# A change to a kernel

A Trainium2 kernel in raw Bass. Each change is traced through the code before it is run; then its result is given, and at the end why.

## The inputs

From the reference program:

~~~python
D_MODEL = 1024
BATCH = 1
SEQ = 512
DEPTH = 2
N_MIXERS = 2
HEAD_DIM = 64
V_DIM = 2 * HEAD_DIM
N_HEADS = D_MODEL // V_DIM
QK_WIDTH = N_HEADS * 2 * HEAD_DIM
V_WIDTH = N_HEADS * V_DIM
ROT_DIM = HEAD_DIM // 4
ROPE_THETA = 500000.0
Q_BLOCK = 128
CONV_WIDTH = 3
CONV_DIM = D_MODEL
D_FF = 4 * D_MODEL
EPS = 1e-6
N_ATTN = (DEPTH + 1) // 2
N_CONV = DEPTH // 2
N_A_LAYERS = DEPTH // 2
N_B_LAYERS = DEPTH - N_A_LAYERS
DN_ALPHA = (2 * DEPTH) ** 0.25
DN_BETA = (8 * DEPTH) ** -0.25
SSD_EXPAND = 2
SSD_D_INNER = SSD_EXPAND * D_MODEL
SSD_HEAD_DIM = 64
SSD_N_HEADS = SSD_D_INNER // SSD_HEAD_DIM
SSD_N_GROUPS = 8
SSD_HEADS_PER_GROUP = SSD_N_HEADS // SSD_N_GROUPS
SSD_D_STATE = 128
SSD_CONV = 4
SSD_CHUNK = 128
SSD_GN = SSD_N_GROUPS * SSD_D_STATE
SSD_CONV_DIM = SSD_D_INNER + 2 * SSD_GN
SSD_IN_DIM = 2 * SSD_D_INNER + 2 * SSD_GN + SSD_N_HEADS
SSD_DT_MIN = 0.001
SSD_DT_MAX = 0.1
MLA_N_HEADS = D_MODEL // 128
MLA_Q_RANK = 384
MLA_KV_RANK = 256
MLA_NOPE = 128
def setup_inputs(seed=0):
    out = dict(first_inputs(seed))
    for name, value in second_inputs(seed + 1).items():
        if name != "x":
            out[name + "_2"] = value
    return out
def setup_inputs(seed=0):
    import zlib
    import numpy as np
    out = dict(_drawn_inputs(seed))
    spreads = {}
    factors = {'attn_lambda_q2': 8.0,
     'norm_mlp_post': 3.092,
     'ssd_conv_b_2': 8.0,
     'ssd_D_2': 8.0,
     'ssd_norm_g_2': 8.0,
     'kv_norm_g_2': 8.0,
     'kv_up_k_2': 3.083,
     'q_down_proj_2': 2.676,
     'q_norm_g_2': 8.0,
     'q_up_proj_2': 2.731,
     'ffn_conv_b_2': 6.678}
    for name, (base, spread) in spreads.items():
        noise = np.random.default_rng([zlib.crc32(name.encode()), seed]).standard_normal(out[name].shape)
        drawn = base * np.exp(spread * noise) if base else spread * noise
        out[name] = __import__('jax').numpy.asarray(drawn.astype(out[name].dtype))
    for name, factor in factors.items():
        out[name] = (out[name] * factor).astype(out[name].dtype)
    return out
~~~

## The kernel

This version passes the check below. Parts that the changes do not touch are left out, as marked.

~~~python
import math
from contextlib import ExitStack, contextmanager
import numpy as np
import concourse.bass as bass
from concourse import mybir
F32 = mybir.dt.float32
F32R = mybir.dt.float32r
I32 = mybir.dt.int32
ACT = mybir.ActivationFunctionType
ALU = mybir.AluOpType
AX_X = mybir.AxisListType.X
P = 128
T = 512
TB = T // P
D = 1024
DT_ = D // P
HEADS = 8
NEG = -float(2 ** 100)
SEED = 8
RING = 6
LEAD = 4
TABLES = RING - 1
SLAB = 1024
HALF_ROT = 8
# ... lines 25 to 32 left out
SSD_H = 32
# ... lines 34 to 38 left out
MLA_NOPE, MLA_ROPE = 128, 64
# ... lines 40 to 44 left out
TRI_W = (512, 512, 256)
def vector_columns():
    at, n = {}, 0
# ... lines 48 to 51 left out
        at[name] = n
# ... lines 53 to 55 left out
    at, n = {}, 0
    for name, k in (("ident", P), ("ones", P), ("rot", P), ("rot2", P), ("mask", P), ("sel", SSD_H),
                    ("cos", T), ("sin", T)):
        at[name] = n
# ... lines 60 to 63 left out
        self.name, self.iters, self.slabs, self.ring = name, iters, slabs, ring
        self.first = None
    def at(self, pos, i):
        return self.first + len(self.slabs) * i + pos
# ... lines 68 to 70 left out
class Slab:
    def __init__(self, slot, k, width, source, use, freed):
        self.slot, self.k, self.width, self.source, self.use, self.freed = slot, k, width, source, use, freed
def loop(eng, n, start=0):
    return range(start, n)
SECTIONS = ("attention", "mlp 0", "conv", "mlp 1", "ssd", "ffn 0", "mla", "ffn 1")
def program(nc, a, out, sections=SECTIONS):
    ctx = ExitStack()
    V, NV = vector_columns()
    C, NC = constant_columns()
    def sb(name, shape, dt=F32):
        return ctx.enter_context(nc.sbuf_tensor(name, shape, dt))
    xT = sb("xT", [P, DT_, T])
    acc = sb("acc", [P, DT_, T])
    stg_offset = -(-nc.sbuf_base // 32) * 32
    stg = sb("stg", [P, RING, SLAB])
    wl = nc.alloc_sbuf_tensor_at("wl", [P, RING, SLAB], F32R, offset=stg_offset)
    wh = sb("wh", [P, RING, SLAB], F32R)
    hh = sb("hh", [P, DT_, T], F32R)
    hl = sb("hl", [P, DT_, T], F32R)
    bf_offset = -(-nc.sbuf_base // 32) * 32 + 10 * 4 * T
    bh = sb("bh", [P, 16, T], F32R)
    bf = nc.alloc_sbuf_tensor_at("bf", [P, 5, T], F32, offset=bf_offset)
    bl = sb("bl", [P, 16, T], F32R)
# ... lines 95 to 101 stand in the diff
    sm = sb("sm", [P, 64])
    fac = sb("fac", [P, 12])
    ln = sb("ln", [P, 16])
    ps = ctx.enter_context(nc.psum_tensor("ps", [P, 8, T], F32))
    ident, ones = con[:, C["ident"]:C["ident"] + P], con[:, C["ones"]:C["ones"] + P]
    rot, rot2 = con[:, C["rot"]:C["rot"] + P], con[:, C["rot2"]:C["rot2"] + P]
# ... lines 108 to 111 left out
    mx, nm, den, inv = sm[:, 16:24], sm[:, 24:32], sm[:, 32:40], sm[:, 40:48]
# ... lines 113 to 118 left out
    def new(name):
        return ctx.enter_context(nc.semaphore(name))
    class s:
        landed = [new(f"landed{k}") for k in range(RING)]
        hi_done = new("hi_done")
        lo_done = new("lo_done")
# ... lines 125 to 142 left out
        const_in = new("const_in")
# ... lines 144 to 184 left out
        v_hi = new("v_hi")
# ... lines 186 to 238 left out
        kvq_copied = new("kvq_copied")
        kvq_norm = new("kvq_norm")
        kvq_hi = new("kvq_hi")
        kvq_lo = new("kvq_lo")
        m_lo = new("m_lo")
# ... lines 244 to 249 left out
        m_raw = new("m_raw")
        m_rot = new("m_rot")
# ... lines 252 to 254 left out
        m_hi = new("m_hi")
        m_rope = new("m_rope")
# ... lines 257 to 262 stand in the diff
        tab_done = new("tab_done")
        kr_rot = new("kr_rot")
        kr_done = new("kr_done")
        kr_zero = new("kr_zero")
    def v(name, j=0):
        if isinstance(j, int):
            return vec[:, V[name] + j:V[name] + j + 1]
        return vec[:, bass.ds(j + V[name], 1)]
# ... lines 271 to 274 left out
    def columns(w, col, width, k0, k):
        sl = slice(col, col + width) if isinstance(col, int) else bass.ds(col, width)
        return w[k0 * P:(k0 + k) * P, sl].rearrange("(k p) c -> p k c", p=P)
# ... lines 278 to 280 left out
    def stage(name, iters, slabs, ring=RING):
        stream.append(Stage(name, iters, slabs, ring))
        return stream[-1]
    def square_stage(name, w, m_tiles, per, kparts, col0=0, krow0=0):
        slabs = []
# ... lines 286 to 292 left out
    for section in sections:
# ... lines 294 to 309 left out
        elif section.startswith("ffn"):
            layer = int(section[-1])
            for half, tiles in enumerate(FFN_HALVES):
                t0 = half * FFN_HALVES[0]
                st_ffn[layer, half] = (
                    stage("gated up", tiles // 2, [
                        (DT_, P, lambda i, n=n, t0=t0, layer=layer: columns(
                            a["ffn_up_2"][layer], (2 * i + (n // 2 + n % 2 * FFN_T + t0)) * P, P, 0, DT_))
                        for n in range(4)]),
                    square_stage("gated down", a["ffn_down_2"][layer], DT_, 2, (tiles // 2, tiles // 2), krow0=t0))
# ... lines 320 to 333 stand in the diff
            st_dt = stage("step sizes", 1, [(DT_, SSD_H, lambda i: columns(
                w_in, 2 * SSD_INNER + 2 * GROUPS * SSD_STATE, SSD_H, 0, DT_))], TABLES)
# ... lines 336 to 339 left out
            for half in range(2):
                st_ssd.append((
# ... lines 342 to 346 left out
    slabs = []
    last_in, uses = [None] * RING, [0] * RING
    tables_read = None
    for st in stream:
        st.first = len(slabs)
        if st.name == "ssd out":
            tables_read = st.first
        for i in range(st.iters):
            for k, width, source in st.slabs:
                slot = min(range(st.ring), key=lambda x: -1 if last_in[x] is None else last_in[x])
# ... lines 357 to 378 stand in the diff
        def lo(self, pool, end):
            while self.lo_next < min(end, len(slabs)):
                slab = slabs[self.lo_next]
                pool.wait_ge(s.hi_done, self.lo_next + 1)
                w = slice(0, slab.k * slab.width)
                pool.tensor_tensor(wl[:, slab.slot, w], stg[:, slab.slot, w], wh[:, slab.slot, w].bitcast(F32),
                                   ALU.subtract).then_inc(s.lo_done, 1)
                self.lo_next += 1
    split = Split()
    def lead(st):
        return LEAD - RING + st.ring
    def hi_after(act, st, pos, i):
        split.hi(act, st.at(pos, i) + 1 + lead(st))
    def lo_after(pool, st, pos, i):
        split.lo(pool, st.at(pos, i) + 1 + lead(st))
    def lo_stage(pool, st):
        split.lo(pool, st.end + lead(st))
    def wait_product(eng, st, pos, i):
        eng.wait_ge(s.multiplied, st.at(pos, i) + 1)
    def product(pe, po, lh, ll, rh, rl, start, stop):
        pe.matmul(po, lh, rh, start=start, stop=False)
        pe.matmul(po, lh, rl, start=False, stop=False)
        return pe.matmul(po, ll, rh, start=False, stop=stop)
    def multiply(pe, st, pos, i, po, xh, xl, x0, col0=0, m=P, first=True, last=True, signal=True, ready=None):
        slab = slabs[st.at(pos, i)]
        slot, k, width = slab.slot, slab.k, slab.width
        pe.wait_ge(s.lo_done, st.at(pos, i) + 1)
        for j in range(k):
            if ready:
                ready(j)
            c = j * width + col0
            end = product(pe, po, wh[:, slot, c:c + m], wl[:, slot, c:c + m], xh[:, x0 + j, :], xl[:, x0 + j, :],
                          first and j == 0, last and j == k - 1)
        if signal:
            end.then_inc(s.multiplied, 1)
    def multiply_together(pe, st, parts, i, h):
        for pos, _ in parts:
            pe.wait_ge(s.lo_done, st.at(pos, i) + 1)
# ... lines 417 to 430 left out
        def __init__(self, st, xh, xl, parts, ready, kind, gather=None, from_parts=False, tail=0):
# ... lines 432 to 573 left out
            def low(n):
                lo_after(pool, self.st, (n % self.tiles + 1) * self.parts - 1, n // self.tiles)
# ... lines 576 to 593 left out
        def evict(self, dve, n, po, cols=slice(0, T)):
# ... lines 595 to 649 left out
        ahead, more, sums = 4, 2, False
# ... lines 651 to 691 left out
        def __init__(self, n, width, eps, bank, bank_in=7):
# ... lines 693 to 870 left out
        def number(self, half, n):
            return half * len(self.tail) + n - self.tail[0]
# ... lines 873 to 1007 left out
        def low(self, eng, half, j):
            cols = half_columns(half)
            eng.wait_ge(s.h_hi, self.then.h + half * DT_ + j + 1)
            eng.tensor_tensor(hl[:, j, cols], self.source(j)[:, cols], hh[:, j, cols].bitcast(F32),
                              ALU.subtract).then_inc(s.h_lo, 1)
# ... lines 1013 to 1049 left out
        def source(self, j):
            return acc[:, j, :] if self.then.gain else xT[:, j, :]
# ... lines 1052 to 1122 left out
        def source(self, j):
            return xT[:, j, :]
# ... lines 1125 to 1131 left out
        def low(self, eng, half, j):
            self.done(eng, j, half)
            super().low(eng, half, j)
# ... lines 1135 to 1168 left out
        for kt in (0, 1, 3, 2):
# ... lines 1170 to 1175 left out
    class DiffAttention:
        V_, K_, A_ = 8, 10, 11
        Q_ = (9, 14)
        cos, sin = cb[:, 0, :], cb[:, 1, :]
# ... lines 1180 to 1212 left out
        def turn(self, pe, h):
            for c in range(2):
                pe.wait_ge(s.raw_done, 3 * h + c + 1)
                pe.matmul(ps[:, 5 + c, :], rot, tmp[:, c, :], start=True, stop=True).then_inc(s.rot_done, 1)
# ... lines 1217 to 1271 left out
        def raw(self, act, h, c, more=True):
            wait_product(act, self.st, c, h)
            act.activation(tmp[:, c, :], ps[:, 5 + c, :], ACT.Copy).then_inc(s.raw_done, 1)
            if more:
                hi_after(act, self.st, c, h)
# ... lines 1277 to 1292 left out
        def v_hi(self, act, h):
            act.wait_ge(s.vt_done, h + 1)
            act.wait_ge(s.cross_rstd, 1)
            for b in range(TB):
                k = slice(b * P, (b + 1) * P)
                act.activation(bh[:, self.V_, k], ps[:, 7, k], ACT.Copy, scale=rstd4[:, b:b + 1]).then_inc(s.v_hi, 1)
# ... lines 1299 to 1367 left out
        def rope(self, dve, h, c):
            dve.wait_ge(s.rot_done, 2 * h + c + 1)
            dve.tensor_tensor(tmp[:, 3 + c, :], ps[:, 5 + c, :], self.sin, ALU.mult).then_inc(s.rope_done, 1)
            dve.tensor_tensor(tmp[:, c, :], tmp[:, c, :], self.cos, ALU.mult).then_inc(s.rope_done, 1)
            dve.wait_ge(s.rope_done, 6 * h + 3 * c + 2)
            dve.tensor_tensor(tmp[:, c, :], tmp[:, c, :], tmp[:, 3 + c, :], ALU.add).then_inc(s.rope_done, 1)
# ... lines 1374 to 1388 left out
        def v_low(self, dve, h):
            dve.wait_ge(s.v_hi, TB * h + TB)
            for b in range(TB):
                k = slice(b * P, (b + 1) * P)
                dve.scalar_tensor_tensor(bl[:, self.V_, k], ps[:, 7, k], rstd4[:, b:b + 1],
                                         bh[:, self.V_, k].bitcast(F32), ALU.mult, ALU.subtract).then_inc(s.v_lo, 1)
# ... lines 1395 to 1403 left out
            def body(h, before):
                self.softmax(dve, h)
                if before:
                    self.out_lo(dve, h - 1)
                self.probs_lo(dve, h)
                self.rope(dve, h + 1, 0)
                self.rope(dve, h + 1, 1)
                self.qk_lo(dve, h + 1)
                self.out_norm(dve, h)
                self.out_scaled(dve, h)
                self.v_low(dve, h + 1)
# ... lines 1415 to 1434 left out
    class ShortConv:
# ... lines 1436 to 1452 left out
        ahead, more, sums = 4, 2, True
# ... lines 1454 to 1470 left out
        def vector(self, dve):
            self.h.red.vector(dve)
            dve.wait_ge(s.conv_factor, 2)
            for i in loop(dve, 4):
                for u in range(2):
# ... lines 1476 to 1494 left out
                    dve.tensor_tensor(tile(bl, 2 * i + u), t0, tile(bh, 2 * i + u).bitcast(F32),
                                      ALU.subtract).then_inc(s.hid_lo, 1)
# ... lines 1497 to 1499 left out
    class GatedUp:
# ... lines 1501 to 1507 left out
        ahead, more, sums = 4, 2, False
        first = 4
        def head(self, pe):
            pe.wait_ge(s.conv_read, SEED + self.before)
# ... lines 1512 to 1514 left out
        def tensor(self, pe):
            for i in loop(pe, self.st.iters, int(self.fresh)):
                for t in range(4):
                    pe.wait_ge(s.conv_read, 4 * i + (SEED + self.before + t - 3))
                    multiply(pe, self.st, t, i, ps[:, t, :], hh, hl, 0)
        def scalar(self, act):
            for i in loop(act, self.st.iters):
                for u in range(2):
                    act.wait_ge(s.hid_lo, 2 * i + (self.hid + u - 1))
                    for n in range(2):
                        wait_product(act, self.st, 2 * u + n, i)
                        act.activation(tmp[:, 3 * u + n, :], ps[:, 2 * u + n, :], ACT.Identity,
                                       bias=v("ffn_b", 2 * i + (self.b0 + n * FFN_T + u)),
                                       scale=self.taps(n, 2, i, u)).then_inc(s.ffn_scaled, 1)
                        hi_after(act, self.st, 2 * u + n, i)
                    act.wait_ge(s.conv_read, 4 * i + (SEED + self.before + 2 * u + 1))
                    act.activation(tmp[:, 3 * u + 2, :], tmp[:, 3 * u, :], ACT.Tanh, scale=0.5).then_inc(s.ffn_gate, 1)
                    act.wait_ge(s.ffn_hidden, 2 * i + (self.n + u + 1))
                    act.activation(tile(bh, 2 * i + u), tmp[:, 3 * u + 1, :], ACT.Copy).then_inc(s.hid_hi, 1)
        def vector(self, dve):
            for i in loop(dve, self.st.iters):
                for u in range(2):
# ... lines 1537 to 1544 left out
                    gate, value, th = (tmp[:, 3 * u + n, :] for n in range(3))
# ... lines 1546 to 1548 left out
                    dve.scalar_tensor_tensor(value, gate, 0.5, value, ALU.mult, ALU.mult).then_inc(s.ffn_hidden, 1)
                    dve.wait_ge(s.hid_hi, 2 * i + (self.hid + u + 1))
                    dve.tensor_tensor(tile(bl, 2 * i + u), value, tile(bh, 2 * i + u).bitcast(F32),
                                      ALU.subtract).then_inc(s.hid_lo, 1)
# ... lines 1553 to 1559 stand in the diff
            self.st, self.h = st, h
            self.kv = Reduction(2, KV_RANK, EPS, 6)
            self.q = Reduction(3, Q_RANK, EPS, 6)
        def tensor(self, pe):
# ... lines 1564 to 1576 stand in the diff
                act.wait_ge(s.kvq_copied, j + 1)
                self.kv.square(act, j, acc[:, j, :])
# ... lines 1579 to 1585 stand in the diff
            wait_product(act, self.st, 5, 0)
# ... lines 1587 to 1596 stand in the diff
            def link(instruction):
# ... lines 1598 to 1608 stand in the diff
                link(dve.scalar_tensor_tensor(r, k, -TWO_PI[1], r, ALU.mult, ALU.add))
                link(dve.scalar_tensor_tensor(r, k, -TWO_PI[2], r, ALU.mult, ALU.add))
                link(dve.tensor_scalar(r, r, 0.5 * math.pi * fn, PI_DOWN, ALU.add, ALU.min))
# ... lines 1612 to 1626 stand in the diff
                red.ready(dve)
                for j in range(count):
# ... lines 1629 to 1631 left out
                    at += 1
            for n, (t, put) in enumerate(zip(self.TILES, self.PUT)):
# ... lines 1634 to 1672 stand in the diff
                q, po = slice(b * P, n), ps[:, bank, off:off + n]
# ... lines 1674 to 1719 stand in the diff
            for n, b in enumerate((3, 2, 0, 1)):
                act.wait_ge(s.m_negmax, 4 * h + MAXED[b])
                bank, off = self.WHERE[b]
                w = (b + 1) * P
# ... lines 1724 to 1772 stand in the diff
                bank, off = self.WHERE[b]
                dve.wait_ge(s.m_scores, 4 * h + self.SCORED[b])
                dve.reduce_max(mx[:, n:n + 1], ps[:, bank, off:off + (b + 1) * P], axis=AX_X).then_inc(s.m_max, 1)
                dve.wait_ge(s.m_max, 4 * h + n + 1)
                dve.tensor_scalar(nm[:, n:n + 1], mx[:, n:n + 1], -self.scale, None, ALU.mult).then_inc(s.m_negmax, 1)
            for n, b in enumerate((3, 2, 0, 1)):
                r = slice(POFF[b], POFF[b] + (b + 1) * P)
                dve.wait_ge(s.m_exp, 4 * h + n + 1)
                dve.reciprocal(inv[:, n:n + 1], den[:, n:n + 1]).then_inc(s.m_inv, 1)
# ... lines 1782 to 1800 stand in the diff
                w = slice(0, TRI_W[b])
                dve.tensor_tensor(bl[:, self.A_ + b, w], ps[:, b, w], bh[:, self.A_ + b, w].bitcast(F32),
                                  ALU.subtract).then_inc(s.m_at_lo, 1)
        def out_lo(self, dve, h):
            dve.wait_ge(s.m_out_hi, h + 1)
            dve.tensor_tensor(tile(bl, h), ps[:, 3, :], tile(bh, h).bitcast(F32), ALU.subtract).then_inc(s.m_out_lo, 1)
# ... lines 1807 to 1834 stand in the diff
    neg_cum, dt_nat = stg[:, TABLES, 0:P], stg[:, TABLES, P:2 * P]
    exp_a = sm[0:SSD_H, 63:64]
    class StepSizes:
# ... lines 1838 to 1841 left out
        ahead, more, sums = 4, 1, False
# ... lines 1843 to 1857 left out
        def turn(self, pe):
            pe.wait_ge(s.cum_done, 4)
            for r in range(TB):
                row, off = TRI[r]
                end = pe.transpose(ps[:, 5, r * SSD_H:(r + 1) * SSD_H], xT[0:SSD_H, row, off:off + P],
                                   ident[0:SSD_H, 0:SSD_H])
            end.then_inc(s.cum_t, 1)
# ... lines 1865 to 1867 left out
        def exponent(self, act):
            act.wait_ge(s.dt_done, 3)
            act.activation(acc[:, 2, 0:P], acc[:, 2, 0:P], ACT.Exp, scale=-1.0).then_inc(s.dt_exp, 1)
# ... lines 1871 to 1876 left out
            def link(instruction):
                n[0] += 1
                instruction.then_inc(s.dt_done, 1)
                dve.wait_ge(s.dt_done, n[0])
# ... lines 1881 to 2163 left out
        def weights(self, dve, i, k):
            j = i + self.g0
            if k == 0:
                dve.wait_ge(s.cb_copied, 3 * j + 3)
            for n, r in enumerate((0, 1, 3, 2)):
                row, off = TRI[r]
                w = slice(off, off + T - r * P)
                c = 4 * j + (r * SSD_H + k)
                dt = dt_nat[:, c:c + 1] if isinstance(c, int) else stg[:, TABLES, bass.ds(c + P, 1)]
                dve.wait_ge(s.e_done, 16 * j + 4 * k + n + 1)
                e = self.decay[k % 2][:, row, w]
                dve.scalar_tensor_tensor(e, e, dt, cb[:, row, w], ALU.mult, ALU.mult).then_inc(s.w_done, 1)
# ... lines 2176 to 2291 left out
    class Start:
        def __init__(self, norm):
            self.norm = norm
        def sync(self, sp):
# ... lines 2296 to 2300 left out
            sp.dma_start(vec[:], a["vecs"]).then_inc(s.vec_in, 16)
# ... lines 2302 to 2306 left out
            load_slabs(sp, 2, 3)
            sp.dma_start(con[:], a["consts"][:, 0:C["mask"]]).then_inc(s.const_in, 16)
            sp.dma_start(acc[:, 0:2, :].rearrange("p a t -> p (a t)")[:, 0:P + SSD_H],
                         a["consts"][:, C["mask"]:C["cos"]]).then_inc(s.const_in, 16)
            sp.dma_start(cb[:, 0:2, :].rearrange("p a t -> p (a t)"),
# ... lines 2312 to 2318 stand in the diff
            dve.wait_ge(s.const_in, 8 * 16)
            dve.tensor_copy(ident_r, ident).then_inc(s.const_r, 1)
# ... lines 2321 to 2332 left out
            dve.scalar_tensor_tensor(lam, lam2[:, 1:2], -LAMBDA_INIT, lam2[:, 0:1],
                                     ALU.add, ALU.subtract).then_inc(s.lam_done, 1)
# ... lines 2335 to 2345 left out
    class Finish:
        def __init__(self, waits):
            self.waits = waits
        def sync(self, sp):
            for half in range(2):
                cols = half_columns(half)
                for j in range(DT_):
                    self.waits(sp, j, half)
                    sp.dma_start(out[j * P:(j + 1) * P, cols], xT[:, j, cols]).then_inc(s.out_done, 16)
            sp.wait_ge(s.out_done, 16 * 2 * DT_)
# ... lines 2356 to 2454 left out
def packed_vectors(x):
    at, n = vector_columns()
    rows = np.zeros((n, P), np.float32)
    def put(name, arr):
        arr = np.ascontiguousarray(arr).reshape(-1)
        k = -(-arr.size // P)
        rows[at[name]:at[name] + k].reshape(-1)[:arr.size] = arr
# ... lines 2462 to 2471 left out
    put("A_log", np.tile(x["ssd_A_log_2"].reshape(-1), 2))
    put("dt_bias", np.tile(x["ssd_dt_bias_2"].reshape(-1), 2))
    put("kv_g", x["kv_norm_g_2"])
    put("q_g", x["q_norm_g_2"])
    put("ffn_w", x["ffn_conv_w_2"])
    put("ffn_b", x["ffn_conv_b_2"])
    put("ln_mix_g", x["ln_mix_g_2"])
    put("ln_mix_b", x["ln_mix_b_2"])
# ... lines 2480 to 2486 stand in the diff
    c = np.zeros((P, n), np.float32)
    c[:, at["ident"]:at["ident"] + P] = np.eye(P)
    c[:, at["ones"]:at["ones"] + P] = 1.0
    r = np.zeros((P, P), np.float32)
    for base in (0, 64):
        for j in range(HALF_ROT):
            r[base + HALF_ROT + j, base + j] = -1.0
# ... lines 2494 to 2502 stand in the diff
    for row in range(2 * SSD_H):
        c[row, at["sel"] + row % SSD_H] = 1.0
    pos = np.arange(T, dtype=np.float32)
    inv = (np.float32(500000.0) ** (-np.arange(0, 2 * HALF_ROT, 2, dtype=np.float32) / (2 * HALF_ROT))).astype(np.float32)
    ang = (pos[None, :] * inv[:, None]).astype(np.float32)
    cos, sin = np.ones((P, T), np.float32), np.zeros((P, T), np.float32)
    for base in (0, 64):
# ... lines 2510 to 2531 left out
~~~

## The check

Each version is built for the chip and then run in the instruction-level simulator with its race detector on. The run must end, and the outputs must be finite and agree with the reference within bounds. A version can fail by a data race, a semaphore race, a deadlock, NaN or inf, wrong values, a read of memory that it has not written, or a refusal by the build. The simulator fills memory that was never written with NaN and refuses most reads of bytes that still belong to an earlier tile.

## Change 1, to the kernel above

~~~diff
--- before.py
+++ after.py
@@ -95,7 +95,7 @@
     vec = sb("vec", [P, NV])
     con = sb("con", [P, C["mask"]])
     cr = sb("cr", [P, P + P + SSD_H], F32R)
-    positions = sb("positions", [64, T], I32)
+    positions = sb("positions", [P, T], I32)
     tmp = sb("tmp", [P, 6, T])
     cb = sb("cb", [P, 3, T])
     diag = sb("diag", [P, T])
@@ -257,6 +257,8 @@
         m_out_hi = new("m_out_hi")
         m_v_hi = new("m_v_hi")
         m_v_lo = new("m_v_lo")
+        m_r_hi = new("m_r_hi")
+        m_r_lo = new("m_r_lo")
         m_max = new("m_max")
         m_inv = new("m_inv")
         ang_done = new("ang_done")
@@ -320,14 +322,26 @@
         elif section == "mla":
             st_lat = stage("latents", 1, [(DT_, P, lambda i: columns(a["kv_down_proj_2"], 0, P, 0, DT_)),
                                           (DT_, P, lambda i: columns(a["kv_down_proj_2"], P, P, 0, DT_)),
-                                          (DT_, 64, lambda i: columns(a["kv_down_proj_2"], 2 * P, 64, 0, DT_)),
+                                          (DT_, P, lambda i: (columns(a["kv_down_proj_2"], 2 * P, MLA_ROPE, 0, DT_),) * 2),
                                           (DT_, P, lambda i: columns(a["q_down_proj_2"][0], 0, P, 0, DT_)),
                                           (DT_, P, lambda i: columns(a["q_down_proj_2"][0], P, P, 0, DT_)),
                                           (DT_, P, lambda i: columns(a["q_down_proj_2"][0], 2 * P, P, 0, DT_))])
-            st_mla = stage("latent attention", HEADS, [
-                (3, 192, lambda i: columns(a["q_up_proj_2"][0], i * 192, 192, 0, 3)),
-                (2, P, lambda i: columns(a["kv_up_k_2"], i * P, P, 0, 2)),
-                (2, P, lambda i: columns(a["kv_up_v_2"], i * P, P, 0, 2))])
+            def nope(i, e):
+                return columns(a["q_up_proj_2"][0], (2 * i + e) * 192, P, 0, 3)
+            def rope(i):
+                return tuple(columns(a["q_up_proj_2"][0], (2 * i + e) * 192 + MLA_NOPE, MLA_ROPE, 0, 3)
+                             for e in range(2))
+            def key(i, e):
+                return columns(a["kv_up_k_2"], (2 * i + e) * P, P, 0, 2)
+            def value(i):
+                return columns(a["kv_up_v_2"], 2 * i * P, 2 * P, 0, 2)
+            def pair(i0, more):
+                return [(3, P, lambda i: nope(i0 + i, 0)), (2, P, lambda i: key(i0 + i, 0)),
+                        (2, 2 * P, lambda i: value(i0 + i)),
+                        (3, P, lambda i: nope(i0 + i, 1)), (2, P, lambda i: key(i0 + i, 1))] + more
+            st_mla = (stage("rope queries", 1, [(3, P, rope)]),
+                      stage("latent attention", HEADS // 2 - 1, pair(0, [(3, P, lambda i: rope(i + 1))])),
+                      stage("latent attention end", 1, pair(HEADS // 2 - 1, [])))
             st_mo = square_stage("latent attention out", a["attn_out_proj_2"][0], DT_, 4, (8,))
         elif section == "ssd":
             w_in = a["ssd_in_proj_2"][0]
@@ -357,22 +371,25 @@
                 freed = last_in[slot]
                 if slot == TABLES and tables_read is not None:
                     freed, tables_read = max(freed, tables_read), None
-                slabs.append(Slab(slot, k, width, source(i), uses[slot], freed))
+                sources = source(i) if isinstance(source(i), tuple) else (source(i),)
+                uses[slot] += len(sources)
+                slabs.append(Slab(slot, k, width, sources, uses[slot], freed))
                 last_in[slot] = len(slabs) - 1
-                uses[slot] += 1
     def load_slabs(sp, first, end):
         for slab in slabs[first:end]:
             if slab.freed is not None:
                 sp.wait_ge(s.multiplied, slab.freed + 1)
-            sp.dma_start(stg[:, slab.slot, 0:slab.k * slab.width].rearrange("p (k c) -> p k c", k=slab.k),
-                         slab.source).then_inc(s.landed[slab.slot], 16)
+            to = stg[:, slab.slot, 0:slab.k * slab.width].rearrange("p (k c) -> p k c", k=slab.k)
+            width = slab.width // len(slab.source)
+            for n, source in enumerate(slab.source):
+                sp.dma_start(to[:, :, n * width:(n + 1) * width], source).then_inc(s.landed[slab.slot], 16)
     class Split:
         def __init__(self):
             self.hi_next = self.lo_next = 0
         def hi(self, act, end):
             while self.hi_next < min(end, len(slabs)):
                 slab = slabs[self.hi_next]
-                act.wait_ge(s.landed[slab.slot], 16 * slab.use + 16)
+                act.wait_ge(s.landed[slab.slot], 16 * slab.use)
                 w = slice(0, slab.k * slab.width)
                 act.activation(wh[:, slab.slot, w], stg[:, slab.slot, w], ACT.Copy).then_inc(s.hi_done, 1)
                 self.hi_next += 1
@@ -1553,7 +1570,7 @@
         def gpsimd(self, pool):
             lo_stage(pool, self.st)
     class Latents:
-        cos, sin = acc[0:64, 6, :], acc[0:64, 7, :]
+        cos, sin = acc[:, 6, :], acc[:, 7, :]
         TILES = (0, 1, 3, 4, 5)
         PUT = (0, 1, 2, 3, 4)
         def __init__(self, st, h):
@@ -1564,13 +1581,13 @@
             for pos in (4, 5):
                 multiply(pe, self.st, pos, 0, ps[:, pos, :], hh, hl, 0)
             pe.wait_ge(s.kvq_copied, 4)
-            pe.matmul(ps[:, 3, :], rot2[0:64, :], acc[0:64, 2, :], start=True, stop=True).then_inc(s.kr_rot, 1)
+            pe.matmul(ps[:, 3, :], rot2, acc[:, 2, :], start=True, stop=True).then_inc(s.kr_rot, 1)
             self.kv.tensor(pe)
             self.q.tensor(pe)
         ahead, more, sums = 4, 2, False
         first = 4
         def head(self, pe):
-            return [(self.st.at(pos, 0), ps[0:MLA_ROPE if pos == 2 else P, pos, :]) for pos in range(4)]
+            return [(self.st.at(pos, 0), ps[:, pos, :]) for pos in range(4)]
         def scalar(self, act):
             split.hi(act, self.st.end)
             for j in range(2):
@@ -1579,7 +1596,7 @@
             self.h.done(act, DT_ - 1)
             for n, table in enumerate((self.sin, self.cos)):
                 act.wait_ge(s.ang_done, 2 + 7 * (n + 1))
-                act.activation(table, tmp[0:64, 2 + n, :], ACT.Sin).then_inc(s.tab_done, 1)
+                act.activation(table, tmp[:, 2 + n, :], ACT.Sin).then_inc(s.tab_done, 1)
             for j in range(3):
                 act.wait_ge(s.kvq_copied, 4 + j)
                 self.q.square(act, j, acc[:, 3 + j, :])
@@ -1587,10 +1604,14 @@
             for n, (t, put) in enumerate(zip(self.TILES, self.PUT)):
                 act.wait_ge(s.kvq_norm, n + 1)
                 act.activation(hh[:, put, :], acc[:, t, :], ACT.Copy).then_inc(s.kvq_hi, 1)
-            act.activation(hh[64:P, 5, :], acc[64:P, 3, :], ACT.Copy, scale=0.0).then_inc(s.kr_zero, 1)
-            act.activation(hl[64:P, 5, :], acc[64:P, 3, :], ACT.Copy, scale=0.0).then_inc(s.kr_zero, 1)
+            for e in range(2):
+                other = slice(64 - 64 * e, 128 - 64 * e)
+                act.activation(hh[other, 5 + e, :], acc[other, 3, :], ACT.Copy, scale=0.0).then_inc(s.kr_zero, 1)
+                act.activation(hl[other, 5 + e, :], acc[other, 3, :], ACT.Copy, scale=0.0).then_inc(s.kr_zero, 1)
             act.wait_ge(s.kr_done, 3)
-            act.activation(hh[0:64, 5, :], acc[0:64, 2, :], ACT.Copy).then_inc(s.kvq_hi, 1)
+            for e in range(2):
+                rows = slice(64 * e, 64 * e + 64)
+                act.activation(hh[rows, 5 + e, :], acc[rows, 2, :], ACT.Copy).then_inc(s.kvq_hi, 1)
             hi_after(act, self.st, 5, 0)
         def vector(self, dve):
             n = [0]
@@ -1598,11 +1619,11 @@
                 n[0] += 1
                 instruction.then_inc(s.ang_done, 1)
                 dve.wait_ge(s.ang_done, n[0])
-            ang, k = tmp[0:64, 0, :], tmp[0:64, 1, :]
+            ang, k = tmp[:, 0, :], tmp[:, 1, :]
             link(dve.tensor_copy(ang, positions[:]))
-            link(dve.tensor_scalar(ang, ang, v("inv_freq")[0:64], None, ALU.mult))
+            link(dve.tensor_scalar(ang, ang, v("inv_freq"), None, ALU.mult))
             for fn in range(2):
-                r = tmp[0:64, 2 + fn, :]
+                r = tmp[:, 2 + fn, :]
                 link(dve.tensor_scalar(k, ang, 1.0 / (2 * math.pi), 0.25 * fn, ALU.mult, ALU.add))
                 link(dve.tensor_scalar(k, k, ROUND, ROUND, ALU.add, ALU.subtract))
                 link(dve.scalar_tensor_tensor(r, k, -TWO_PI[0], ang, ALU.mult, ALU.add))
@@ -1612,15 +1633,14 @@
                 link(dve.tensor_scalar(r, r, -PI_DOWN, None, ALU.max))
             self.h.done(dve, DT_ - 1)
             for pos in range(6):
-                m = MLA_ROPE if pos == 2 else P
                 wait_product(dve, self.st, pos, 0)
-                dve.tensor_copy(acc[0:m, pos, :], ps[0:m, pos, :]).then_inc(s.kvq_copied, 1)
+                dve.tensor_copy(acc[:, pos, :], ps[:, pos, :]).then_inc(s.kvq_copied, 1)
             dve.wait_ge(s.tab_done, 2)
             dve.wait_ge(s.kr_rot, 1)
-            dve.tensor_tensor(tmp[0:64, 0, :], ps[0:64, 3, :], self.sin, ALU.mult).then_inc(s.kr_done, 1)
-            dve.tensor_tensor(acc[0:64, 2, :], acc[0:64, 2, :], self.cos, ALU.mult).then_inc(s.kr_done, 1)
+            dve.tensor_tensor(tmp[:, 0, :], ps[:, 3, :], self.sin, ALU.mult).then_inc(s.kr_done, 1)
+            dve.tensor_tensor(acc[:, 2, :], acc[:, 2, :], self.cos, ALU.mult).then_inc(s.kr_done, 1)
             dve.wait_ge(s.kr_done, 2)
-            dve.tensor_tensor(acc[0:64, 2, :], acc[0:64, 2, :], tmp[0:64, 0, :], ALU.add).then_inc(s.kr_done, 1)
+            dve.tensor_tensor(acc[:, 2, :], acc[:, 2, :], tmp[:, 0, :], ALU.add).then_inc(s.kr_done, 1)
             at = 0
             for red, gain, count in ((self.kv, "kv_g", 2), (self.q, "q_g", 3)):
                 red.vector(dve)
@@ -1634,39 +1654,59 @@
                 dve.wait_ge(s.kvq_hi, n + 1)
                 dve.tensor_tensor(hl[:, put, :], acc[:, t, :], hh[:, put, :].bitcast(F32),
                                   ALU.subtract).then_inc(s.kvq_lo, 1)
-            dve.wait_ge(s.kvq_hi, 6)
-            dve.tensor_tensor(hl[0:64, 5, :], acc[0:64, 2, :], hh[0:64, 5, :].bitcast(F32),
-                              ALU.subtract).then_inc(s.kvq_lo, 1)
+            for e in range(2):
+                rows = slice(64 * e, 64 * e + 64)
+                dve.wait_ge(s.kvq_hi, 6 + e)
+                dve.tensor_tensor(hl[rows, 5 + e, :], acc[rows, 2, :], hh[rows, 5 + e, :].bitcast(F32),
+                                  ALU.subtract).then_inc(s.kvq_lo, 1)
         def gpsimd(self, pool):
             split.lo(pool, self.st.end)
             self.kv.gpsimd(pool)
             self.q.gpsimd(pool)
             lo_stage(pool, self.st)
     class LatentAttention:
-        QN, QR, KN, V_, A_ = 8, 9, 10, 11, 12
+        QN, QR, KN, A_ = 8, 9, 10, 12
+        V_ = (11, 15)
         WHERE = {3: (0, 0), 2: (1, 0), 0: (1, 384), 1: (2, 0)}
         SCORED = {3: 1, 2: 3, 0: 3, 1: 4}
+        V_BANK = (7, 4)
         prob = acc[:, 0:3, :].rearrange("p a t -> p (a t)")
         scale = (MLA_NOPE + MLA_ROPE) ** -0.5
         def __init__(self, st):
             self.st = st
-        def project_q(self, pe, h):
-            multiply(pe, self.st, 0, h, ps[:, 5, :], hh, hl, 2, signal=False)
-            multiply(pe, self.st, 0, h, ps[0:64, 4, :], hh, hl, 2, col0=MLA_NOPE, m=MLA_ROPE)
-        def project_kv(self, pe, h):
-            multiply(pe, self.st, 1, h, ps[:, 6, :], hh, hl, 0)
-            slab = slabs[self.st.at(2, h)]
+        def weights(self, kind, n):
+            if kind == "rope":
+                return (self.st[1], 5, n - 1) if n else (self.st[0], 0, 0)
+            i, pos = (n, 2) if kind == "value" else (n // 2, {"nope": 0, "key": 1}[kind] + 3 * (n % 2))
+            return (self.st[1], pos, i) if i < self.st[1].iters else (self.st[2], pos, 0)
+        def number(self, kind, n):
+            st, pos, i = self.weights(kind, n)
+            return st.at(pos, i)
+        def project_nope(self, pe, h):
+            multiply(pe, *self.weights("nope", h), ps[:, 5, :], hh, hl, 2)
+        def project_key(self, pe, h):
+            multiply(pe, *self.weights("key", h), ps[:, 6, :], hh, hl, 0)
+        def project_rope(self, pe, p):
+            if p:
+                pe.wait_ge(s.m_v_lo, 4 * p)
+            multiply(pe, *self.weights("rope", p), ps[:, 4, :], hh, hl, 2)
+        def project_value(self, pe, p):
+            pe.wait_ge(s.m_rope, 3 * p + 1)
+            number = self.number("value", p)
+            slab = slabs[number]
             slot, k, width = slab.slot, slab.k, slab.width
-            pe.wait_ge(s.lo_done, self.st.at(2, h) + 1)
+            pe.wait_ge(s.lo_done, number + 1)
             for b in range(TB):
                 tok = slice(b * P, (b + 1) * P)
+                po = ps[:, self.V_BANK[b // 2], b % 2 * width:(b % 2 + 1) * width]
                 for j in range(k):
                     w = slice(j * width, (j + 1) * width)
-                    end = product(pe, ps[:, 7, tok], hh[:, j, tok], hl[:, j, tok], wh[:, slot, w], wl[:, slot, w],
+                    end = product(pe, po, hh[:, j, tok], hl[:, j, tok], wh[:, slot, w], wl[:, slot, w],
                                   j == 0, j == k - 1)
             end.then_inc(s.multiplied, 1)
         def scores(self, pe, h):
-            pe.wait_ge(s.m_lo, 3 * h + 3)
+            pe.wait_ge(s.m_lo, 2 * h + 2)
+            pe.wait_ge(s.m_r_lo, h // 2 + 1)
             for b in (3, 2, 0, 1):
                 bank, off = self.WHERE[b]
                 n = (b + 1) * P
@@ -1674,46 +1714,50 @@
                 product(pe, po, bh[:, self.QN, q], bl[:, self.QN, q], bh[:, self.KN, 0:n], bl[:, self.KN, 0:n],
                         True, False)
                 pe.matmul(ps[:, bank, off + n - P:off + n], ident_r, mask_r, start=False, stop=False)
-                product(pe, po, bh[:, self.QR, q], bl[:, self.QR, q], hh[:, 5, 0:n], hl[:, 5, 0:n],
+                kr = 5 + h % 2
+                product(pe, po, bh[:, self.QR, q], bl[:, self.QR, q], hh[:, kr, 0:n], hl[:, kr, 0:n],
                         False, True).then_inc(s.m_scores, 1)
         def probs_turned(self, pe, h):
             pe.wait_ge(s.m_combined, 4 * h + 4)
             attended(pe.transpose, self.prob, s.m_at)
         def values(self, pe, h):
-            pe.wait_ge(s.m_v_lo, h + 1)
+            pe.wait_ge(s.m_v_lo, 4 * (h // 2) + 4)
             pe.wait_ge(s.m_out_lo, h + SEED)
             for kt in range(TB):
                 t, off = TRI[kt]
                 w, k = slice(off, off + (TB - kt) * P), slice(kt * P, (kt + 1) * P)
-                end = product(pe, ps[:, 3, kt * P:T], bh[:, self.V_, k], bl[:, self.V_, k],
+                v = self.V_[h % 2]
+                end = product(pe, ps[:, 3, kt * P:T], bh[:, v, k], bl[:, v, k],
                               bh[:, self.A_ + t, w], bl[:, self.A_ + t, w], kt == 0, kt == TB - 1)
             end.then_inc(s.m_pv, 1)
-        def turn(self, pe, h):
-            pe.wait_ge(s.m_raw, h + 1)
+        def turn(self, pe, p):
+            pe.wait_ge(s.m_raw, p + 1)
             pe.matmul(ps[:, 4, :], rot2, tmp[:, 0, :], start=True, stop=True).then_inc(s.m_rot, 1)
         def tensor(self, pe):
-            pe.wait_ge(s.kvq_lo, 6)
-            pe.wait_ge(s.kr_zero, 2)
-            self.project_q(pe, 0)
-            self.project_kv(pe, 0)
+            pe.wait_ge(s.kvq_lo, 7)
+            pe.wait_ge(s.kr_zero, 4)
+            self.project_rope(pe, 0)
+            self.project_nope(pe, 0)
             self.turn(pe, 0)
-            def body(h, before, ahead=True):
-                if before:
+            self.project_key(pe, 0)
+            self.project_value(pe, 0)
+            for h in range(HEADS):
+                if h:
                     pe.wait_ge(s.m_at_lo, 3 * h)
                 self.scores(pe, h)
-                if before:
+                if h:
                     self.values(pe, h - 1)
-                if ahead:
-                    self.project_q(pe, h + 1)
-                    self.turn(pe, h + 1)
+                more = h < HEADS - 1
+                if h % 2 and more:
+                    self.turn(pe, h // 2 + 1)
+                if more:
+                    self.project_nope(pe, h + 1)
+                    self.project_key(pe, h + 1)
                 self.probs_turned(pe, h)
-                if ahead:
-                    pe.wait_ge(s.m_v_lo, h + 1)
-                    self.project_kv(pe, h + 1)
-            body(0, False)
-            for h in loop(pe, HEADS - 1, 1):
-                body(h, True)
-            body(HEADS - 1, True, False)
+                if h % 2 and more:
+                    self.project_value(pe, h // 2 + 1)
+                elif h + 2 < HEADS:
+                    self.project_rope(pe, h // 2 + 1)
             pe.wait_ge(s.m_at_lo, 3 * HEADS)
             self.values(pe, HEADS - 1)
         def exps(self, act, h):
@@ -1724,49 +1768,62 @@
                 act.activation(self.prob[:, POFF[b]:POFF[b] + w], ps[:, bank, off:off + w], ACT.Exp,
                                bias=nm[:, n:n + 1], scale=self.scale,
                                accum_out=den[:, n:n + 1]).then_inc(s.m_exp, 1)
-        def raw(self, act, h):
-            wait_product(act, self.st, 0, h)
-            act.activation(tmp[0:64, 0, :], ps[0:64, 4, :], ACT.Copy).then_inc(s.m_raw, 1)
+        def raw(self, act, p):
+            wait_product(act, *self.weights("rope", p))
+            if p:
+                act.wait_ge(s.m_r_lo, p)
+            act.activation(tmp[:, 0, :], ps[:, 4, :], ACT.Copy).then_inc(s.m_raw, 1)
+        def nope_hi(self, act, h):
+            wait_product(act, *self.weights("nope", h))
             act.activation(bh[:, self.QN, :], ps[:, 5, :], ACT.Copy).then_inc(s.m_hi, 1)
+        def k_hi(self, act, h):
+            wait_product(act, *self.weights("key", h))
+            act.activation(bh[:, self.KN, :], ps[:, 6, :], ACT.Copy).then_inc(s.m_hi, 1)
         def probs_hi(self, act, h):
             for b in range(3):
                 act.wait_ge(s.m_at, 3 * h + b + 1)
                 act.activation(bh[:, self.A_ + b, 0:TRI_W[b]], ps[:, b, 0:TRI_W[b]], ACT.Copy).then_inc(s.m_at_hi, 1)
-        def rope_hi(self, act, h):
-            act.wait_ge(s.m_rope, 3 * h + 3)
-            act.activation(bh[0:64, self.QR, :], tmp[0:64, 0, :], ACT.Copy).then_inc(s.m_hi, 1)
-        def k_hi(self, act, h):
-            wait_product(act, self.st, 1, h)
-            act.activation(bh[:, self.KN, :], ps[:, 6, :], ACT.Copy).then_inc(s.m_hi, 1)
-        def v_hi(self, act, h):
-            wait_product(act, self.st, 2, h)
-            act.activation(bh[:, self.V_, :], ps[:, 7, :], ACT.Copy).then_inc(s.m_v_hi, 1)
+        def rope_hi(self, act, p):
+            act.wait_ge(s.m_rope, 3 * p + 3)
+            act.activation(bh[:, self.QR, :], tmp[:, 0, :], ACT.Copy).then_inc(s.m_r_hi, 1)
+        def value_views(self):
+            for n, bank in enumerate(self.V_BANK):
+                for e in range(2):
+                    src = ps[:, bank, :].rearrange("p (b e c) -> p b e c", b=2, e=2)[:, :, e, :]
+                    to = [x[:, self.V_[e], n * 256:(n + 1) * 256].rearrange("p (b c) -> p b c", b=2) for x in (bh, bl)]
+                    yield src, to[0], to[1]
+        def v_hi(self, act, p):
+            wait_product(act, *self.weights("value", p))
+            for src, hi, _ in self.value_views():
+                act.activation(hi, src, ACT.Copy).then_inc(s.m_v_hi, 1)
         def out_hi(self, act, h):
             act.wait_ge(s.m_pv, h + 1)
             act.activation(tile(bh, h), ps[:, 3, :], ACT.Copy).then_inc(s.m_out_hi, 1)
         def scalar(self, act):
             self.raw(act, 0)
+            self.nope_hi(act, 0)
+            self.k_hi(act, 0)
             self.rope_hi(act, 0)
-            self.k_hi(act, 0)
-            self.v_hi(act, 0)
-            hi_after(act, self.st, 2, 0)
-            def body(h, before, ahead=True):
+            split.hi(act, self.number("key", 1) + 1)
+            for h in range(HEADS):
                 self.exps(act, h)
-                if before:
+                if h:
                     self.out_hi(act, h - 1)
-                    self.v_hi(act, h)
-                if ahead:
-                    self.raw(act, h + 1)
+                if h % 2 == 0:
+                    self.v_hi(act, h // 2)
+                more = h < HEADS - 1
+                if more:
+                    self.nope_hi(act, h + 1)
+                if h % 2 and more:
+                    self.rope_hi(act, h // 2 + 1)
+                if more:
+                    self.k_hi(act, h + 1)
                 self.probs_hi(act, h)
-                if ahead:
-                    self.rope_hi(act, h + 1)
-                    self.k_hi(act, h + 1)
-                    hi_after(act, self.st, 1, h + 1)
-            body(0, False)
-            for h in loop(act, HEADS - 1, 1):
-                body(h, True)
-            body(HEADS - 1, True, False)
-            split.hi(act, self.st.end + lead(self.st))
+                if h % 2 == 0 and h + 2 < HEADS:
+                    self.raw(act, h // 2 + 1)
+                if more:
+                    split.hi(act, self.number("key", h + 1) + 1 + LEAD)
+            split.hi(act, self.st[2].end + LEAD)
             self.out_hi(act, HEADS - 1)
         def softmax(self, dve, h):
             for n, b in enumerate((3, 2, 0, 1)):
@@ -1782,19 +1839,23 @@
                 dve.wait_ge(s.m_inv, 4 * h + n + 1)
                 dve.tensor_scalar(self.prob[:, r], self.prob[:, r], inv[:, n:n + 1], None,
                                   ALU.mult).then_inc(s.m_combined, 1)
-        def low(self, dve, h, n, t, src, rows=P):
-            dve.wait_ge(s.m_hi, 3 * h + n + 1)
-            dve.tensor_tensor(bl[0:rows, t, :], src, bh[0:rows, t, :].bitcast(F32), ALU.subtract).then_inc(s.m_lo, 1)
-        def v_low(self, dve, h):
-            dve.wait_ge(s.m_v_hi, h + 1)
-            dve.tensor_tensor(bl[:, self.V_, :], ps[:, 7, :], bh[:, self.V_, :].bitcast(F32),
-                              ALU.subtract).then_inc(s.m_v_lo, 1)
-        def rope(self, dve, h):
-            dve.wait_ge(s.m_rot, h + 1)
-            dve.tensor_tensor(tmp[0:64, 1, :], ps[0:64, 4, :], Latents.sin, ALU.mult).then_inc(s.m_rope, 1)
-            dve.tensor_tensor(tmp[0:64, 0, :], tmp[0:64, 0, :], Latents.cos, ALU.mult).then_inc(s.m_rope, 1)
-            dve.wait_ge(s.m_rope, 3 * h + 2)
-            dve.tensor_tensor(tmp[0:64, 0, :], tmp[0:64, 0, :], tmp[0:64, 1, :], ALU.add).then_inc(s.m_rope, 1)
+        def low(self, dve, h, n, t, src):
+            dve.wait_ge(s.m_hi, 2 * h + n + 1)
+            dve.tensor_tensor(bl[:, t, :], src, bh[:, t, :].bitcast(F32), ALU.subtract).then_inc(s.m_lo, 1)
+        def v_low(self, dve, p):
+            for n, (src, hi, lo) in enumerate(self.value_views()):
+                dve.wait_ge(s.m_v_hi, 4 * p + n + 1)
+                dve.tensor_tensor(lo, src, hi.bitcast(F32), ALU.subtract).then_inc(s.m_v_lo, 1)
+        def rope(self, dve, p):
+            dve.wait_ge(s.m_rot, p + 1)
+            dve.tensor_tensor(tmp[:, 1, :], ps[:, 4, :], Latents.sin, ALU.mult).then_inc(s.m_rope, 1)
+            dve.tensor_tensor(tmp[:, 0, :], tmp[:, 0, :], Latents.cos, ALU.mult).then_inc(s.m_rope, 1)
+            dve.wait_ge(s.m_rope, 3 * p + 2)
+            dve.tensor_tensor(tmp[:, 0, :], tmp[:, 0, :], tmp[:, 1, :], ALU.add).then_inc(s.m_rope, 1)
+        def rope_low(self, dve, p):
+            dve.wait_ge(s.m_r_hi, p + 1)
+            dve.tensor_tensor(bl[:, self.QR, :], tmp[:, 0, :], bh[:, self.QR, :].bitcast(F32),
+                              ALU.subtract).then_inc(s.m_r_lo, 1)
         def probs_lo(self, dve, h):
             for b in range(3):
                 dve.wait_ge(s.m_at_hi, 3 * h + b + 1)
@@ -1807,28 +1868,27 @@
         def vector(self, dve):
             self.low(dve, 0, 0, self.QN, ps[:, 5, :])
             self.rope(dve, 0)
-            self.low(dve, 0, 1, self.QR, tmp[0:64, 0, :], rows=64)
-            self.low(dve, 0, 2, self.KN, ps[:, 6, :])
-            self.v_low(dve, 0)
-            def body(h, before, ahead=True):
+            self.low(dve, 0, 1, self.KN, ps[:, 6, :])
+            self.rope_low(dve, 0)
+            for h in range(HEADS):
                 self.softmax(dve, h)
-                if before:
+                if h:
                     self.out_lo(dve, h - 1)
-                    self.v_low(dve, h)
-                if ahead:
+                if h % 2 == 0:
+                    self.v_low(dve, h // 2)
+                more = h < HEADS - 1
+                if h % 2 and more:
+                    self.rope(dve, h // 2 + 1)
+                if more:
                     self.low(dve, h + 1, 0, self.QN, ps[:, 5, :])
-                    self.rope(dve, h + 1)
+                if h % 2 and more:
+                    self.rope_low(dve, h // 2 + 1)
+                if more:
+                    self.low(dve, h + 1, 1, self.KN, ps[:, 6, :])
                 self.probs_lo(dve, h)
-                if ahead:
-                    self.low(dve, h + 1, 1, self.QR, tmp[0:64, 0, :], rows=64)
-                    self.low(dve, h + 1, 2, self.KN, ps[:, 6, :])
-            body(0, False)
-            for h in loop(dve, HEADS - 1, 1):
-                body(h, True)
-            body(HEADS - 1, True, False)
             self.out_lo(dve, HEADS - 1)
         def gpsimd(self, pool):
-            lo_stage(pool, self.st)
+            lo_stage(pool, self.st[2])
         def ready(self, pe, k):
             pe.wait_ge(s.m_out_lo, SEED + k + 1)
     CUM = [wh[:, TABLES, 0:T], wh[:, TABLES, T:2 * T], wl[:, TABLES, 256:512]]
@@ -2312,7 +2372,7 @@
                          a["consts"][:, C["cos"]:C["cos"] + 2 * T]).then_inc(s.const_in, 16)
             for n, x in enumerate(("attn_lambda_q1", "attn_lambda_k1", "attn_lambda_q2", "attn_lambda_k2")):
                 sp.dma_start(tmp[:, 3, 64 * n:64 * n + 64], a[x].to_broadcast([P, 64])).then_inc(s.const_in, 16)
-            sp.dma_start(positions[:], a["positions_2"].to_broadcast([64, T])).then_inc(s.const_in, 16)
+            sp.dma_start(positions[:], a["positions_2"].to_broadcast([P, T])).then_inc(s.const_in, 16)
         def vector(self, dve):
             dve.memset(half4, -0.5)
             self.norm.vector(dve)
@@ -2480,7 +2540,7 @@
     put("ln_ffn_g", x["ln_ffn_g_2"])
     put("ln_ffn_b", x["ln_ffn_b_2"])
     inv = (1.0 / (np.float32(10000.0) ** (np.arange(0, MLA_ROPE, 2, dtype=np.float32) / MLA_ROPE))).astype(np.float32)
-    put("inv_freq", np.concatenate([inv, inv]))
+    put("inv_freq", np.concatenate([inv] * 4))
     return np.ascontiguousarray(rows.T)
 def constants():
     at, n = constant_columns()
@@ -2494,9 +2554,10 @@
             r[base + j, base + HALF_ROT + j] = 1.0
     c[:, at["rot"]:at["rot"] + P] = r
     r = np.zeros((P, P), np.float32)
-    for j in range(32):
-        r[32 + j, j] = -1.0
-        r[j, 32 + j] = 1.0
+    for base in (0, 64):
+        for j in range(32):
+            r[base + 32 + j, base + j] = -1.0
+            r[base + j, base + 32 + j] = 1.0
     c[:, at["rot2"]:at["rot2"] + P] = r
     q, k = np.meshgrid(np.arange(P), np.arange(P), indexing="ij")
     c[:, at["mask"]:at["mask"] + P] = np.where(k > q, NEG, 0.0)
~~~

### Trace

1. The hunks in order.
- `positions` grows from 64 to 128 partitions, with the same bytes per partition.
- Semaphores `m_r_hi` and `m_r_lo` are new.
- Slab lists: latents pos 2 becomes a two-source slab. `st_mla` becomes three stages of 1, 3×6 and 5 slabs.
- `Slab.use` and `s.landed` now count DMAs.
- Latents: tables, angles and the rope key cover 128 partitions. `hh`/`hl` tiles 5 and 6 hold the two zero-padded rope keys. `kvq_hi`/`kvq_lo` reach 7 and `kr_zero` reaches 4.
- LatentAttention: values come per pair in banks 7 and 4, the rope per pair in bank 4, and `V_` is tiles 11 and 15. `m_lo` and `m_hi` count 2 per head, and the calls on PE, ACT and DVE are reordered.
- The host side: `inv_freq` ×4, `rot2` block-diagonal; in `Start.sync` the DMA of `positions` broadcasts to P.

2. Landing counts. `uses[slot] += len(sources)` comes before the `Slab` is built, and `act.wait_ge(s.landed[slab.slot], 16 * slab.use)`. A first one-source slab waits 16, and a two-source slab after it waits 48. The Trainium skill's DMA page warns that an intermediate value on a shared semaphore says nothing. Here the wait is for the sum of every DMA issued on the slot, and the slot's next load waits for `multiplied` of its previous slab. It closes.

3. Latents. Is every row of the padded keys written? For e=0 the zero goes to `hh[64:128, 5]` and the copy to `hh[0:64, 5]`; for e=1 to `hh[0:64, 6]` and `hh[64:128, 6]`, and `hl` likewise. PE waits `kvq_lo` 7 and `kr_zero` 4, which are 5+2 and 2×2. The duplicated columns put the key in both halves of `acc[:, 2, :]`, and `rot2` rotates each half separately. DVE operands start on equal partitions. It closes.

4. Slab order against PE order. Let R be the index of the "rope queries" slab. Then `st[1].first` = R+1: nope0 R+1, key0 R+2, value0 R+3, nope1 R+4, key1 R+5, rope1 R+6, nope2 R+7, key2 R+8, value1 R+9, nope3 R+10, key3 R+11, rope2 R+12. PE issues rope0, nope0, key0, value0; then in h=0 nope1, key1, rope1; in h=1 nope2, key2, value1; in h=2 nope3, key3, rope2; in h=5 nope6, key6, value3; in h=6 nope7, key7. The orders agree, so each `multiplied` count means its own slab.

5. Bank 4 is shared by rope, turn and half of the values. `project_rope(p)` waits `m_v_lo` 4p, so the last V reads have ended. `turn` waits `m_raw` p+1, so ACT has read the product. `project_value(p)` waits `m_rope` 3p+1, so DVE has read the rotated tile. Banks 5 and 6 are rewritten only after `scores(h)`, which waits `m_lo` 2h+2, after both readers. No collision is seen.

6. The value layout. Bank n holds "p (b e c)" for token blocks 2n and 2n+1. `value_views` writes tile `V_[e]`, columns n·256 onwards, so block kt sits at kt·128, which `values` reads. Each group in a bank finishes before the next one starts, so clearing the bank's written-bits loses no sum. It closes.

7. `tmp[:, 0, :]`. `raw(p)` waits `m_r_lo` p, after DVE's last read in `rope_low(p-1)`. QR is rewritten by `rope_hi` only after `m_rope`, which DVE gives after `softmax(h)` has waited for `m_scores` up to 4h+4. It closes.

8. How far does ACT split the slabs ahead of PE? PE's `multiply` waits `s.lo_done` at index+1. The pool's `lo` waits `pool.wait_ge(s.hi_done, self.lo_next + 1)`. Only ACT's `split.hi(act, end)` raises `hi_done`, for indices below `end`.
- At the end of Latents, `hi_after(act, self.st, 5, 0)`: `lead` is LEAD-RING+ring = 4, the slab is R-1, so `end` = R+4 and the last slab is value0.
- In `scalar` of LatentAttention, `split.hi(act, self.number("key", 1) + 1)`: `weights("key", 1)` gives st[1], pos 4, i 0, hence R+5, and `end` = R+6. The last slab split is key1.

9. ACT in body h=0 runs `exps(0)`, no `out_hi`, `v_hi(0)`, `nope_hi(1)`, no `rope_hi`, `k_hi(1)`, `probs_hi(0)`. Then `if h % 2 == 0 and h + 2 < HEADS: self.raw(act, h // 2 + 1)` is `raw(act, 1)`. Only after it comes `split.hi(act, self.number("key", h + 1) + 1 + LEAD)` with `end` = R+10. `raw(act, 1)` begins with `wait_product(act, *self.weights("rope", 1))`: st[1], pos 5, i 0, slab R+6, so `multiplied` ≥ R+7.

10. Can slab R+6 be multiplied before that split? PE at the end of body h=0 takes `elif h + 2 < HEADS: self.project_rope(pe, 1)`. Its `m_v_lo` 4 is met, and `multiply` then waits `lo_done` ≥ R+7. The pool needs `hi_done` ≥ R+7, but ACT has issued only R+6 splits. ACT stands in front of the next `split.hi`, in `raw(act, 1)`, waiting on PE. The cycle is ACT on PE, PE on the pool, the pool on ACT. Does another call in body 0 split? `exps`, `v_hi`, `nope_hi`, `k_hi` and `probs_hi` are printed whole and hold no `split.hi` or `hi_after`. The cycle does not depend on timing.

11. Later trips for comparison. At the end of body h=1, `end` = key2+1+4 = R+13, which covers rope2 at R+12 before `raw(act, 2)` in body 2. Only the first pair step is short, by one slab.

12. Weighing. Steps 2 to 7 close. Step 10 is a closed wait cycle on every schedule, reached in head 0 of the latent attention before any output of the kernel leaves. The expected failure is that the run never ends.

Verdict before the run: it deadlocks (chance of passing: 4 in 100).

### Result

The version failed with a data race.

~~~text
PsumBankConflict: PSUM bank conflict (core 0): DVE READ(ps) and the earlier Activation READ(ps) both use PSUM bank 7, partitions 0-31, and nothing orders them: the earlier instruction is Activation instruction #1415 and engine DVE is only synchronized with Activation instructions through #1414.
Prior Instruction I-5228 : ACT Activation out=[dt.float32r@bh_set+7680:[[8192, 128], [1, 256]]] in=[dt.float32@ps_set+3712:[[4096, 128], [256, 2], [1, 128]], 0, 1, 0] func=ActivationFunctionType.Copy  update:S[m_v_hi]++1
Current Instruction I-9135 : DVE TensorTensor wait:S[m_v_hi]>=1 out=[dt.float32r@bl_set+5632:[[8192, 128], [1, 256]]] in=[dt.float32@ps_set+3584:[[4096, 128], [256, 2], [1, 128]], dt.float32@bh_set+5632:[[8192, 128], [1, 256]]] op=AluOpType.subtract  update:S[m_v_lo]++1
~~~

## Trying a fix

The earlier line is ACT's read at `ps_set+3712`, writing `bh_set+7680`: bank 7 starts at 7·512 = 3584, so this is view n=1 (e=1, tile 15). The current line is DVE's read at 3584, view n=0, behind `m_v_hi` >= 1. The change made `value_views` give two views per bank, but `v_low` waits `4 * p + n + 1`, one view at a time. Views 0 and 1 share bank 7, views 2 and 3 bank 4, so DVE must wait for counts 2 and 4 of the pair. The same slip sits at n=2; the rounded wait mends both. Steps 8 to 10 hold as well: before `raw(act, 1)` ACT splits only to slab R+5, while rope1 is R+6. Extending the first split by that slab mends it.

~~~diff
--- before.py
+++ after.py
@@ -1805,5 +1805,5 @@
             self.k_hi(act, 0)
             self.rope_hi(act, 0)
-            split.hi(act, self.number("key", 1) + 1)
+            split.hi(act, self.number("rope", 1) + 1)
             for h in range(HEADS):
                 self.exps(act, h)
@@ -1845,5 +1845,5 @@
         def v_low(self, dve, p):
             for n, (src, hi, lo) in enumerate(self.value_views()):
-                dve.wait_ge(s.m_v_hi, 4 * p + n + 1)
+                dve.wait_ge(s.m_v_hi, 4 * p + n // 2 * 2 + 2)
                 dve.tensor_tensor(lo, src, hi.bitcast(F32), ALU.subtract).then_inc(s.m_v_lo, 1)
         def rope(self, dve, p):
~~~

The waits become 4p+2, 4p+2, 4p+4, 4p+4, so ACT has left a bank before DVE reads it, and ACT's four increments need nothing from `v_low`. The longer split needs slab R+6 landed, hence R multiplied, which `raw(act, 0)` has already awaited. Later splits reach rope2 and rope3 in time. The risk is a further ordering or value fault behind these two, for instance in left-out lines. Chance of passing: 85 in 100.

The patched version passed the check.

The run confirms that the patched version as a whole passes; it was not run on a chip. The rounded wait cures the fault: ACT's second read and DVE's first read of banks 7 and 4 no longer overlap, while work on different banks still may. The longer split makes ACT await one more slab before `exps(0)`. No run showed the hang or tested either hunk alone, so the split's need rests on the recount from the code.

## Why change 1 failed

The deciding rule goes by bank and quadrant, not by columns, and the Trainium skill's PSUM page states it with reads against reads included. Before the change, one ACT copy of bank 7 with one increment preceded the DVE read, so waiting for that increment covered the whole bank.

A chip would be harmed when the reads overlap: the skill page measures `PSUM_COLLISION` and mostly wrong data for colliding ScalarE and VectorE reads.

The second fault, which the code shows and no run reached, has its own rule: before ACT waits for a slab's product, it must already have issued that slab's split, because the product needs `lo_done` and that needs `hi_done`.

The trace in hindsight. Step 5 went wrong. It covered bank 4 and the rewriting of banks 5 and 6, then wrote "No collision is seen" without pairing ACT's value reads with DVE's. Step 6 followed `value_views` for layout and the order of the matmul groups, and never put the `m_v_hi` increments beside the `v_low` wait. It was assumed that a wait for one's own view is enough.

The wait cycle of steps 8 to 10 recounts correctly. It looks like a real second fault, but the failing run stopped before it, because `v_hi(0)` and `v_low(0)` come earlier in head 0. The patched version does not have it: the early split now reaches R+6, and `raw` keeps its place before the next split. Step 12's claim that steps 2 to 7 close was false because of step 5, and its expected failure was not the one met: the run ended in the bank conflict before it could reach the hang.

To carry over. When one PSUM evacuation by ScalarE is cut into several reads of the same bank, check that VectorE's access is ordered against every ScalarE read of that bank in the same partition quadrants, not only against the read of the columns VectorE needs.
